# A change to a kernel

A Trainium2 kernel in Tile. Each change is traced through the code before it is run; then its result is given, and at the end why.

## The inputs

From the reference program:

~~~python
D_MODEL = 2048
BATCH = 1
SEQ = 256
DEPTH = 1
LRU_WIDTH = D_MODEL
LRU_HEADS = 16
LRU_HEAD_DIM = LRU_WIDTH // LRU_HEADS
CONV_W = 4
LRU_C = 8.0
HEAD_DIM = 128
N_Q_HEADS = 16
N_KV_HEADS = 4
GQA_GROUP = N_Q_HEADS // N_KV_HEADS
WINDOW = 128
ATTN_WIDTH = N_Q_HEADS * HEAD_DIM
KV_WIDTH = N_KV_HEADS * HEAD_DIM
N_BRANCHES = 2
C_IN = 2 * LRU_WIDTH + ATTN_WIDTH + 2 * KV_WIDTH + N_BRANCHES * D_MODEL
SPLITS = tuple(np.cumsum([LRU_WIDTH, LRU_WIDTH, ATTN_WIDTH, KV_WIDTH, KV_WIDTH]).tolist())
FFN_HIDDEN = int(math.ceil(8 * D_MODEL / 3 / 256) * 256)
N_MOD = 6
EPS = 1e-6
kernel_name = "hybrid_rglru_swa_sink_adaln_block"
_drawn_inputs = setup_inputs
def setup_inputs(seed: int = 0) -> dict:
    key = jax.random.key(seed)
    ks = jax.random.split(key, 24)
    f32 = jnp.float32
    def nrm(k, shape, scale):
        return jax.random.normal(k, shape, f32) * scale
    a0 = jax.random.uniform(ks[11], (DEPTH, LRU_WIDTH), f32, 0.9, 0.999)
    p0 = a0 ** (1.0 / LRU_C)
    lru_lambda = jnp.log(p0) - jnp.log1p(-p0)
    return {
        "x": nrm(ks[0], (BATCH, SEQ, D_MODEL), 1.0),
        "c": nrm(ks[1], (BATCH, D_MODEL), 1.0),
        "ada_w": nrm(ks[2], (DEPTH, D_MODEL, N_MOD * D_MODEL), D_MODEL ** -0.5),
        "ada_b": nrm(ks[3], (DEPTH, N_MOD * D_MODEL), 0.01),
        "norm1_g": 1.0 + nrm(ks[4], (DEPTH, D_MODEL), 0.02),
        "w_in": nrm(ks[5], (DEPTH, D_MODEL, C_IN), D_MODEL ** -0.5),
        "b_in": nrm(ks[6], (DEPTH, C_IN), 0.01),
        "conv_w": nrm(ks[7], (DEPTH, CONV_W, LRU_WIDTH), CONV_W ** -0.5),
        "conv_b": nrm(ks[8], (DEPTH, LRU_WIDTH), 0.01),
        "lru_wa": nrm(ks[9], (DEPTH, LRU_HEADS, LRU_HEAD_DIM, LRU_HEAD_DIM), LRU_HEAD_DIM ** -0.5),
        "lru_ba": nrm(ks[10], (DEPTH, LRU_WIDTH), 0.01),
        "lru_wx": nrm(ks[12], (DEPTH, LRU_HEADS, LRU_HEAD_DIM, LRU_HEAD_DIM), LRU_HEAD_DIM ** -0.5),
        "lru_bx": nrm(ks[13], (DEPTH, LRU_WIDTH), 0.01),
        "lru_lambda": lru_lambda,
        "sinks": nrm(ks[14], (DEPTH, N_Q_HEADS), 0.5),
        "w_lru_out": nrm(ks[15], (DEPTH, LRU_WIDTH, D_MODEL), LRU_WIDTH ** -0.5),
        "w_attn_out": nrm(ks[16], (DEPTH, ATTN_WIDTH, D_MODEL), ATTN_WIDTH ** -0.5),
        "w_o": nrm(ks[17], (DEPTH, D_MODEL, D_MODEL), D_MODEL ** -0.5),
        "norm2_g": 1.0 + nrm(ks[18], (DEPTH, D_MODEL), 0.02),
        "w_ffn_in": nrm(ks[19], (DEPTH, D_MODEL, 2 * FFN_HIDDEN), D_MODEL ** -0.5),
        "w_ffn_out": nrm(ks[20], (DEPTH, FFN_HIDDEN, D_MODEL), FFN_HIDDEN ** -0.5),
        "final_g": 1.0 + nrm(ks[21], (D_MODEL,), 0.02),
    }
def setup_inputs(seed=0):
    import zlib
    import numpy as np
    out = dict(_drawn_inputs(seed))
    spreads = {}
    factors = {'ada_b': 2.782,
     'norm1_g': 4.259,
     'b_in': 4.816,
     'conv_b': 5.821,
     'lru_ba': 40.35,
     'lru_bx': 27.97,
     'sinks': 7.97,
     'norm2_g': 4.583,
     'final_g': 7.701}
    for name, (base, spread) in spreads.items():
        noise = np.random.default_rng([zlib.crc32(name.encode()), seed]).standard_normal(out[name].shape)
        drawn = base * np.exp(spread * noise) if base else spread * noise
        out[name] = __import__('jax').numpy.asarray(drawn.astype(out[name].dtype))
    for name, factor in factors.items():
        out[name] = (out[name] * factor).astype(out[name].dtype)
    return out
~~~

## The kernel

This version passes the check below. Parts that the changes do not touch are left out, as marked.

~~~python
import math
from contextlib import ExitStack
import concourse.bass as bass
import concourse.tile as tile
from concourse import mybir
from concourse.masks import make_identity
from concourse._compat import with_exitstack
F32 = mybir.dt.float32
F32R = mybir.dt.float32r
AF = mybir.ActivationFunctionType
ALU = mybir.AluOpType
AX = mybir.AxisListType
PSUM = bass.MemoryType.PSUM
P = 128
D = 2048
S = 256
NK = D // P
HID = 5632
NH = HID // P
EPS = 1e-6
NEG = -1.0e30
QK = 128 ** -0.5
CH = 1024
V_C, V_N1, V_N2 = 0, 16, 32
V_BIN = 48
V_CW = V_BIN + 88
V_CB = V_CW + 64
V_BA, V_BX, V_LAM = V_CB + 16, V_CB + 32, V_CB + 48
V_ADA = V_CB + 64
V_SINK = V_ADA + 96
NV = V_SINK + 16
SL_U, SL_LG, SL_Q, SL_K, SL_V, SL_GL, SL_GA = 0, 4, 8, 12, 13, 14, 18
ADA_L = (2, 4, 3, 5)
PIECES = ((0, 3), (3, 7), (7, 11), (11, 16))
AHEAD, N_HI, N_LO, N_ADA, N_B4 = 6, 4, 3, 3, 24
SLACK = 1.5
T_PE, T_DVE, T_ACT = 2.62 / 1024, 1.13 / 1024, 0.95 / 1024
@with_exitstack
def hybrid_layer(
    ctx: ExitStack, tc, vecs, x_t, ada_s, ada_l, w_in, bv_row, lru_w, w_lru, w_att, w_o,
    w_f1, w_f2a, w_f2b, w_f2c, fg_row, out,
):
    nc = tc.nc
    ctx.enter_context(tc.manual_schedule())
    const = ctx.enter_context(tc.tile_pool(name="const", bufs=1))
    wp = ctx.enter_context(tc.tile_pool(name="wp", bufs=1))
    hp = ctx.enter_context(tc.tile_pool(name="hp", bufs=2))
    bp = ctx.enter_context(tc.tile_pool(name="bp", bufs=N_B4))
    ap_ = ctx.enter_context(tc.tile_pool(name="ap", bufs=1))
    sp = ctx.enter_context(tc.tile_pool(name="sp", bufs=2))
    ps_w = ctx.enter_context(tc.tile_pool(name="ps_w", bufs=4, space=PSUM))
    ps_m = ctx.enter_context(tc.tile_pool(name="ps_m", bufs=4, space=PSUM))
    dp = ctx.enter_context(tc.tile_pool(name="dp", bufs=1, space=bass.MemoryType.DRAM))
    used = {"b4": 0, "m": 0}
    room = {"b4": N_B4 - 2, "m": 4}
    def free(b4=0, m=0):
        used["b4"] -= b4
        used["m"] -= m
    def b4(name, dt=F32, shape=(4, S)):
        used["b4"] += 1
        return bp.tile([P, *shape], dt, tag="b4", name=name)
    def wtile(name):
        return ps_w.tile([P, 2, S], F32, tag="w", name=name)
    def mtile(name):
        used["m"] += 1
        return ps_m.tile([P, 512], F32, tag="m", name=name)
    def f32(ap):
        return ap.bitcast(F32)
    def rows(t):
        return slice(t * P, (t + 1) * P)
    vec = const.tile([P, NV], F32, name="vec")
    nc.sync.dma_start(vec, vecs)
    def load_x(name):
        ts = []
        for q in range(4):
            t = b4(f"{name}{q}")
            nc.sync.dma_start(t, x_t[:, 4 * q:4 * q + 4, :])
            ts.append(t)
        return ts
    xT = load_x("xT")
    cact = const.tile([P, NK], F32, name="cact")
    nc.scalar.activation(cact, vec[:, V_C:V_C + NK], AF.Silu)
    ident = const.tile([P, P], F32, name="ident")
    make_identity(nc, ident)
    ones = const.tile([P, P], F32, name="ones")
    nc.vector.memset(ones, 1.0)
    mask = const.tile([P, 256], F32, name="mask")
# ... lines 88 to 92 left out
    nc.gpsimd.affine_select(
        out=mask[:, P:256], in_=mask[:, P:256], compare_op=ALU.is_ge, fill=NEG, base=0,
        pattern=[[-1, P]], channel_multiplier=1,
    )
    eps_t = const.tile([P, 1], F32, name="eps_t")
    nc.vector.memset(eps_t, EPS)
    clock = {"pe": 0.0, "dve": 0.0, "act": 0.0}
    def charge(dve=0.0, act=0.0):
        clock["dve"] = max(clock["dve"], clock["pe"]) + dve
        clock["act"] = max(clock["act"], clock["pe"]) + act
    posts = []
    sides = []
    def run_posts():
        for g in list(posts):
            try:
                charge(*next(g))
            except StopIteration:
                posts.remove(g)
    class Side:
        def __init__(self, gen, most=1):
            self.gen, self.most = gen, most
            self.cost = next(gen)
        def fits(self):
            c = self.cost
            return all(n == 0 or used[k] + n <= room[k] for k, n in zip(("b4", "m"), c[2:4])) and (len(c) < 5 or c[4]())
        def advance(self):
            if self.cost is None or not self.fits():
                return False
            charge(*self.cost[:2])
            self.cost = next(self.gen, None)
            return True
        def finish(self):
            while self.advance():
                pass
            assert self.cost is None
    def run_sides(end):
        for s in sides:
            for _ in range(s.most):
                if s.cost is None:
                    break
                if (
                    max(clock["dve"], clock["pe"]) + s.cost[0] > end + SLACK
                    or max(clock["act"], clock["pe"]) + s.cost[1] > end + SLACK
                    or not s.advance()
                ):
                    break
    items = []
    live = {}
    at = {"load": 0, "hi": 0, "lo": 0}
    def do_load(i):
        src, cols = items[i][0], items[i][1]
        raw = wp.tile([P, CH], F32, tag="raw", name=f"raw{i}", bufs=AHEAD - 1)
        nc.sync.dma_start(raw[:, :cols], src)
        live[i] = [raw, None, None]
    def do_hi(i):
        cols, keep = items[i][1], items[i][4]
        if keep:
            hi = b4(f"hi{i}", F32R, (CH,))
        else:
            hi = wp.tile([P, CH], F32R, tag="hi", name=f"hi{i}", bufs=N_HI)
        nc.scalar.copy(hi[:, :cols], live[i][0][:, :cols])
        charge(0, cols * T_ACT)
        live[i][1] = hi
    def do_lo(i):
        cols, keep = items[i][1], items[i][4]
        if keep:
            lo = b4(f"lo{i}", F32R, (CH,))
        else:
            lo = wp.tile([P, CH], F32R, tag="lo", name=f"lo{i}", bufs=N_LO)
        raw, hi = live[i][0], live[i][1]
        nc.vector.tensor_tensor(lo[:, :cols], raw[:, :cols], f32(hi[:, :cols]), op=ALU.subtract)
        charge(cols * T_DVE, 0)
        live[i][2] = lo
        live[i][0] = None
    def upto(what, fn, n):
        while at[what] < min(n, len(items)):
            fn(at[what])
            at[what] += 1
    def step(i):
        _, cols, mm, post, _, weight = items[i]
        end = clock["pe"] + cols * T_PE * weight
        run_posts()
        upto("load", do_load, i + AHEAD)
        upto("hi", do_hi, i + N_HI)
        upto("lo", do_lo, i + N_LO)
        _, hi, lo = live.pop(i)
        mm(hi, lo)
        run_sides(end)
        clock["pe"] = end
        if post is not None:
            posts.append(post())
    def mm3(ps, l, r, start, stop):
        (lh, ll), (rh, rl) = l, r
        nc.tensor.matmul(ps, lhsT=lh, rhs=rh, start=start, stop=False, skip_group_check=True)
        nc.tensor.matmul(ps, lhsT=lh, rhs=rl, start=False, stop=False, skip_group_check=True)
        nc.tensor.matmul(ps, lhsT=ll, rhs=rh, start=False, stop=stop, skip_group_check=True)
    def add_slab(slab, name, act, k0, k1, post, in_rows=False, before=None):
        banks = []
        def products(a, b):
            def go(hi, lo):
                if a == k0:
                    if before is not None:
                        before()
                    banks.extend(wtile(f"{name}_{k0}_{i}") for i in range(2))
                for kt in range(a, b):
                    first, last = kt == k0, kt == k1 - 1
                    ah, al = act(kt)
                    c0 = (kt - a) * 512
                    if in_rows:
                        w = (hi[:, c0:c0 + 512], lo[:, c0:c0 + 512])
                        for t in range(2):
                            mm3(
                                banks[t].rearrange("p j n -> p (j n)"), (ah[:, rows(t)], al[:, rows(t)]), w, first, last
                            )
                    else:
                        for f in range(4):
                            cs = slice(c0 + f * P, c0 + (f + 1) * P)
                            mm3(
                                banks[f // 2][:, f % 2, :], (hi[:, cs], lo[:, cs]), (ah, al), first and f % 2 == 0, last
                            )
            return go
        for a in range(k0, k1, 2):
            b = min(a + 2, k1)
            items.append((
                slab[:, a * 512:b * 512], (b - a) * 512, products(a, b), (lambda: post(banks)) if b == k1 else None,
                False, 1,
            ))
    modc = const.tile([P, 6, NK], F32, name="modc")
    def add_bias(m, cols, n, k0):
        dst = modc[:, m, k0:k0 + n]
        vb = V_ADA + m * NK + k0
        nc.vector.tensor_tensor(dst, cols, vec[:, vb:vb + n], op=ALU.add)
        if m in (1, 4):
            g = (V_N1 if m == 1 else V_N2) + k0
            nc.vector.scalar_tensor_tensor(dst, dst, 1.0, vec[:, g:g + n], op0=ALU.add, op1=ALU.mult)
    def col_sums(pa, n, name):
        cols = mtile(name)
        for f in range(n):
            nc.tensor.matmul(
                cols[:, f:f + 1], lhsT=pa[:, f * P:(f + 1) * P], rhs=ones[:, 0:1],
                start=f == 0, stop=True, skip_group_check=True,
            )
        return cols
    def ada_dot(src, w, name, bufs=N_ADA, tags=("araw",) * N_ADA):
        n = NK * w // CH
        src = src.rearrange("(c p n) -> c p n", p=P, n=CH)
        got = []
        def fetch(c):
            tag = tags[c % bufs]
            raw = wp.tile([P, CH], F32, tag=tag, name=f"{name}_{c}", bufs=N_ADA if tag == "araw" else AHEAD - 1)
            nc.sync.dma_start(raw, src[c])
            got.append(raw)
        yield 0, 0
        for c in range(bufs - 1):
            fetch(c)
        yield CH * T_DVE, 0
        pa = ap_.tile([P, 2048], F32, tag="pal", name=name)[:, :w]
        for c in range(n):
            if c + bufs - 1 < n:
                fetch(c + bufs - 1)
            raw, c0 = got[c], 0
            while c0 < CH:
                kt, w0 = divmod(c * CH + c0, w)
                m = min(CH - c0, w - w0)
                r, p = raw[:, c0:c0 + m], pa[:, w0:w0 + m]
                if kt == 0:
                    nc.vector.tensor_scalar(p, r, cact[:, 0:1], None, op0=ALU.mult)
                else:
                    nc.vector.scalar_tensor_tensor(p, r, cact[:, kt:kt + 1], p, op0=ALU.mult, op1=ALU.add)
                c0 += m
            got[c] = None
            if c < n - 1:
                yield CH * T_DVE, 0
        yield 0, 0, 0, 1
        return pa
    h_hi = hp.tile([P, NK, S], F32R, tag="h", name="h_hi")
    h_lo = hp.tile([P, NK, S], F32R, tag="h", name="h_lo")
    hact = lambda kt: (h_hi[:, kt, :], h_lo[:, kt, :])
    normed = {}
    def x_norm(q, rx):
        nc.vector.tensor_tensor(xT[q], xT[q], rx.unsqueeze(1).broadcast_to([P, 4, S]), op=ALU.mult)
        normed[q] = True
    FIRST = N_ADA + AHEAD - 1, ("raw",) * (AHEAD - 1) + ("araw",) * N_ADA
    def ada_start(i):
        k0, k1 = PIECES[i]
        n = k1 - k0
        pa = yield from ada_dot(ada_s[k0 * 2 * P * D:k1 * 2 * P * D], 2 * n * P, f"as{i}", *(FIRST if i == 0 else ()))
        cols = col_sums(pa, 2 * n, f"mc{i}")
        qs = [q for q in range(k0 // 4, (k1 - 1) // 4 + 1) if q not in normed]
        yield 0.2 + 1.13 * len(qs), 0
        add_bias(1, cols[:, 0:n], n, k0)
        add_bias(0, cols[:, n:2 * n], n, k0)
        free(m=1)
        for q in qs:
            x_norm(q, rx)
        for k in range(k0, k1, 2):
            yield 0, 0.7 * min(2, k1 - k)
            ts_ = []
            for kt in range(k, min(k + 2, k1)):
                tj = sp.tile([P, S], F32, tag="t2", name=f"hx{kt}")
                nc.scalar.activation(
                    tj, xT[kt // 4][:, kt % 4, :], AF.Identity,
                    bias=modc[:, 0, kt:kt + 1], scale=modc[:, 1, kt:kt + 1],
                )
                nc.scalar.copy(h_hi[:, kt, :], tj)
                ts_.append((kt, tj))
            yield 0.33 * len(ts_), 0
            for kt, tj in ts_:
                nc.vector.tensor_tensor(h_lo[:, kt, :], tj, f32(h_hi[:, kt, :]), op=ALU.subtract)
    START = [s + g for g in range(4) for s in (SL_U, SL_LG)] + [SL_K, SL_V] + list(range(SL_Q, SL_Q + 4))
    ready = set()
    acc = {}
    def start_post(i, s):
        def post(banks):
            if i == 0:
                acc[s] = b4(f"acc{s}")
            a = acc[s]
            if i > 0:
                for b in range(2):
                    a2 = a[:, 2 * b:2 * b + 2, :]
                    nc.vector.tensor_tensor(a2, banks[b], a2, op=ALU.add)
                yield 1.2, 0
            elif s == SL_V:
                for b in range(2):
                    nc.vector.tensor_tensor(
                        a[:, 2 * b:2 * b + 2, :], banks[b], bvb.rearrange("p (j n) -> p j n", n=S), op=ALU.add
                    )
                yield 1.2, 0
            else:
                for f in range(4):
                    v = V_BIN + 4 * s + f
                    nc.scalar.activation(a[:, f, :], banks[f // 2][:, f % 2, :], AF.Identity, bias=vec[:, v:v + 1])
                yield 0, 1.6
            if i == 0 and s == SL_V:
                free(b4=1)
            if i == len(PIECES) - 1:
                ready.add(s)
        return post
    start_sides = {}
    def piece_ready(i):
        def before():
            start_sides[i].finish()
            sides[:] = [s for s in sides if s is not start_sides[i]]
            if i + 1 < len(PIECES):
                start_sides[i + 1] = Side(ada_start(i + 1), 2)
                sides.insert(0, start_sides[i + 1])
            else:
                free(b4=4)
                sides.extend([*mix, ada_mid])
        return before
# ... lines 343 to 349 left out
    def ada_vec(m):
        pa = yield from ada_dot(ada_l[ADA_L.index(m)], D, f"al{m}")
        if m != 5:
            cols = col_sums(pa, NK, f"mcl{m}")
            yield 0.2, 0
            add_bias(m, cols[:, 0:NK], NK, 0)
            free(m=1)
            return
        for c in range(4):
            if c:
                yield 0.8, 0
            dgs = []
            for j in range(4):
                b = V_ADA + m * NK + 4 * c + j
                dg = sp.tile([P, P], F32, tag="dg", name=f"dg{c}{j}", bufs=4)
                nc.vector.tensor_scalar(dg, ident, vec[:, b:b + 1], None, op0=ALU.mult)
                dgs.append(dg)
            yield 0, 0, 0, 1
            pb = mtile(f"pb{c}")
            cs = slice(c * 512, (c + 1) * 512)
            nc.tensor.matmul(pb, lhsT=ones, rhs=pa[:, cs], start=True, stop=False, skip_group_check=True)
            for j in range(4):
                nc.tensor.matmul(
                    pb[:, j * P:(j + 1) * P], lhsT=ones, rhs=dgs[j], start=False, stop=True, skip_group_check=True
                )
            yield 0, 0.55
            nc.scalar.copy(pa[:, cs], pb)
            free(m=1)
        bcs[m] = pa
    def chain(ms):
        for m in ms:
            yield from ada_vec(m)
    nsp = const.tile([P, NK], F32, name="nsp")
    psp = const.tile([P, NK], F32, name="psp")
    def decay():
        lam = vec[:, V_LAM:V_LAM + NK]
        e_ = sp.tile([P, NK], F32, tag="sm", name="e_")
        z_ = sp.tile([P, NK], F32, tag="sm2", name="z_")
        w_ = sp.tile([P, NK], F32, tag="sm3", name="w_")
        yield 0.2, 0
        nc.vector.tensor_scalar(e_, lam, -1.0, None, op0=ALU.mult)
        nc.vector.tensor_tensor(z_, e_, lam, op=ALU.max)
        yield 0, 1.5
        nc.scalar.activation(z_, z_, AF.Exp, scale=-1.0)
        yield 1, 0
        nc.vector.tensor_scalar(w_, z_, 2.0, None, op0=ALU.add)
        nc.vector.reciprocal(w_, w_)
        nc.vector.tensor_tensor(z_, z_, w_, op=ALU.mult)
        nc.vector.tensor_tensor(w_, z_, z_, op=ALU.mult)
        nc.vector.memset(nsp, 1.0 / 19.0)
        for n in (17, 15, 13, 11, 9, 7, 5, 3, 1):
            if n in (15, 9, 3):
                yield 1, 0
            nc.vector.tensor_tensor(nsp, nsp, w_, op=ALU.mult)
            nc.vector.tensor_scalar(nsp, nsp, 1.0 / n, None, op0=ALU.add)
        yield 1, 0
        nc.vector.tensor_tensor(nsp, nsp, z_, op=ALU.mult)
        nc.vector.tensor_scalar(e_, e_, 0.0, None, op0=ALU.max)
        nc.vector.scalar_tensor_tensor(psp, nsp, 2.0, e_, op0=ALU.mult, op1=ALU.add)
        nc.vector.tensor_scalar(nsp, psp, -8.0, None, op0=ALU.mult)
        nc.vector.tensor_scalar(psp, psp, 8.0, None, op0=ALU.mult)
    y_hi, y_lo = {}, {}
    def lru(g):
        yield 0, 0, 4, 0, lambda: {SL_U + g, SL_LG + g, "decay"} <= ready
        u, gate = acc[SL_U + g], acc[SL_LG + g]
        lw = b4(f"lw{g}", F32, (2, 4, P))
        uc, r, ig = b4(f"uc{g}"), b4(f"r{g}"), b4(f"ig{g}")
        nc.sync.dma_start(lw, lru_w[g])
        for j in range(4):
            if j % 2 == 0:
                yield 2.4, 0
            h = 4 * g + j
            cw = lambda k: vec[:, V_CW + 16 * k + h:V_CW + 16 * k + h + 1]
            nc.vector.tensor_scalar(
                uc[:, j, :], u[:, j, :], cw(3), vec[:, V_CB + h:V_CB + h + 1], op0=ALU.mult, op1=ALU.add
            )
            for k in range(3):
                d = 3 - k
                nc.vector.scalar_tensor_tensor(
                    uc[:, j, d:], u[:, j, :S - d], cw(k), uc[:, j, d:], op0=ALU.mult, op1=ALU.add
                )
        waiting = []
        def sigmoids():
            for ps, dst, i, vb in waiting:
                for j in range(2):
                    h = 4 * g + 2 * i + j
                    nc.scalar.activation(dst[:, 2 * i + j, :], ps[:, j, :], AF.Sigmoid, bias=vec[:, vb + h:vb + h + 1])
            waiting.clear()
            free(m=2)
        for i in range(2):
# ... lines 440 to 442 left out
            for w, dst, vb in ((0, r, V_BA), (1, ig, V_BX)):
                ps = mtile(f"lr{g}{w}{i}").rearrange("p (j n) -> p j n", n=S)
                for j in range(2):
# ... lines 446 to 448 left out
                    )
                waiting.append((ps, dst, i, vb))
        free(b4=1)
        yield 0, 1.4
# ... lines 453 to 463 left out
        yield 1.13, 0
        nc.vector.scalar_tensor_tensor(b2, b2, 1.0, r, op0=ALU.add, op1=ALU.mult)
        yield 0, 2.3
        nc.scalar.activation(b2, b2, AF.Sqrt)
# ... lines 468 to 471 left out
        for j in range(4):
            nc.vector.tensor_tensor_scan(uc[:, j, :], a[:, j, :], ig[:, j, :], 0.0, op0=ALU.mult, op1=ALU.add)
        nc.vector.tensor_tensor(uc, uc, gate, op=ALU.mult)
        free(b4=5)
# ... lines 476 to 478 left out
        yield 1.13, 0
        nc.vector.tensor_tensor(yl, uc, f32(yh), op=ALU.subtract)
        free(b4=1)
        y_hi[g], y_lo[g] = yh, yl
    at_hi, at_lo = {}, {}
    def attention(g):
        yield 0, 0, 3, 0, lambda: {SL_Q + g, SL_K, SL_V} <= ready
        qT, kT = acc[SL_Q + g], acc[SL_K]
        vt = acc[SL_V].rearrange("p (t a) n -> p t (a n)", t=2)
        oh, ol = b4(f"oh{g}", F32R), b4(f"ol{g}", F32R)
        sink = vec[:, V_SINK + 4 * g:V_SINK + 4 * g + 4]
        for blk in range(2):
            nkeys = P * (blk + 1)
# ... lines 492 to 495 left out
            for i in range(4 // per):
                ps = mtile(f"s{g}{blk}{i}").rearrange("p (j n) -> p j n", n=nkeys)
                for j in range(per):
                    nc.tensor.matmul(
                        ps[:, j, :], lhsT=qT[:, i * per + j, blk * P:(blk + 1) * P], rhs=kT[:, g, :nkeys],
                        start=j == 0, stop=True, skip_group_check=True,
                    )
                pss.append(ps)
            yield 0.6 * (blk + 1), 0
            if blk == 1:
# ... lines 506 to 508 left out
            for i, ps in enumerate(pss):
                nc.vector.scalar_tensor_tensor(
                    sc[:, i * per:(i + 1) * per, :], ps, QK, mk.unsqueeze(1).broadcast_to([P, per, nkeys]),
                    op0=ALU.mult, op1=ALU.add,
                )
            mx = sp.tile([P, 4], F32, tag="mx", name=f"mx{g}{blk}")
            nm = sp.tile([P, 4], F32, tag="nm", name=f"nm{g}{blk}")
            den = sp.tile([P, 4], F32, tag="den", name=f"den{g}{blk}")
            es = sp.tile([P, 4], F32, tag="es", name=f"es{g}{blk}")
# ... lines 518 to 526 left out
            yield 0.8 + 0.3 * blk, 0
            nc.vector.tensor_tensor(den, den, es, op=ALU.add)
            nc.vector.reciprocal(den, den)
            for j in range(4):
                nc.vector.tensor_scalar(sc[:, j, :], sc[:, j, :], den[:, j:j + 1], None, op0=ALU.mult)
            yield 0, 0, 0, blk + 1
            pts, pTs = [], []
            for kb in range(blk + 1):
                pt = mtile(f"pt{g}{blk}{kb}")
                for j in range(4):
                    nc.tensor.transpose(pt[:, j * P:(j + 1) * P], sc[:, j, kb * P:(kb + 1) * P], ident)
                pts.append(pt)
            yield 0, 0.55 * (blk + 1)
            for kb in range(blk + 1):
                pT = sp.tile([P, 512], F32, tag="t2", name=f"pT{g}{blk}{kb}")
                nc.scalar.copy(pT, pts[kb])
                pTs.append(pT)
            free(m=blk + 1)
            yield 0, 0, 0, 1
# ... lines 546 to 551 left out
            nc.scalar.copy(oh[:, :, dst], pov)
            yield 0.6, 0
            nc.vector.tensor_tensor(ol[:, :, dst], pov, f32(oh[:, :, dst]), op=ALU.subtract)
            free(m=1)
        free(b4=2)
        at_hi[g], at_lo[g] = oh, ol
    def mixers(gs):
        if gs[0] == 0:
            yield from decay()
            ready.add("decay")
        for g in gs:
            yield from lru(g)
        for g in gs:
            yield from attention(g)
    gl, ga, m_hi, m_lo = {}, {}, {}, {}
    def gate_post(s, i, to):
        def post(banks):
            dst = b4(f"gate{s}")
            for f in range(4):
                b = V_BIN + 4 * s + f
                nc.scalar.activation(dst[:, f, :], banks[f // 2][:, f % 2, :], AF.Sigmoid, bias=vec[:, b:b + 1])
            to[i] = dst
            yield 0, 1.8
        return post
    def lru_post(s):
        def post(banks):
            if s == 3:
                free(b4=8)
            for i in range(2):
                a2 = gl[s][:, 2 * i:2 * i + 2, :]
                nc.vector.tensor_tensor(a2, banks[i], a2, op=ALU.mult)
            yield 1.2, 0
        return post
    def att_post(s):
        def post(banks):
            for i in range(2):
                a2 = ga[s][:, 2 * i:2 * i + 2, :]
                nc.vector.tensor_tensor(a2, banks[i], a2, op=ALU.mult)
            yield 1.2, 0
            nc.vector.tensor_tensor(ga[s], ga[s], gl[s], op=ALU.add)
            yield 1.13, 0
            mh = b4(f"mh{s}", F32R)
            nc.scalar.copy(mh, ga[s])
            yield 0, 0.95
            ml = b4(f"ml{s}", F32R)
            nc.vector.tensor_tensor(ml, ga[s], f32(mh), op=ALU.subtract)
            m_hi[s], m_lo[s] = mh, ml
            free(b4=2)
            yield 1.13, 0
        return post
    def force(g):
        return mix[g % 2].advance() or mix[1 - g % 2].advance()
    def of(his, los, until=None):
        def act(kt):
            g = kt // 4
            while until is not None and g not in los:
                assert until(g), (used, [x.cost for x in mix])
            while until is None and g not in los:
                run_posts()
            return his[kt // 4][:, kt % 4, :], los[kt // 4][:, kt % 4, :]
        return act
    for i in range(4):
        add_slab(w_in[SL_GL + i], f"wgl{i}", hact, 0, NK, gate_post(SL_GL + i, i, gl))
    yact = of(y_hi, y_lo, lambda g: force(g))
    aact = of(at_hi, at_lo, lambda g: force(g))
    for s in range(4):
        add_slab(w_lru[s], f"wl{s}", yact, 0, NK, lru_post(s))
# ... lines 619 to 622 left out
    x1d = dp.tile([S, D], F32, name="x1d")
    x1T, second = [], {}
    def o_post(s):
        def post(banks):
            if s == 0:
                x1T.extend(load_x("x1T"))
                second["fs"] = b4("fs2")
            if s == 3:
                second["banks"] = banks
                return
            yield 0, 0
            for f in range(4):
                xf = x1T[s][:, f, :]
                nc.vector.scalar_tensor_tensor(
                    xf, banks[f // 2][:, f % 2, :], modc[:, 2, 4 * s + f:4 * s + f + 1], xf,
                    op0=ALU.mult, op1=ALU.add,
                )
            yield 1.3, 0
            sq = b4(f"sq{s}")
            nc.scalar.activation(sq, x1T[s], AF.Square)
            yield 0, 0.95
            nc.vector.tensor_reduce(second["fs"][:, s, :], sq.rearrange("p k s -> p s k"), axis=AX.X, op=ALU.add)
            yield 1.14, 0
        return post
    mact = of(m_hi, m_lo)
    def x_first():
        ada_mid.finish()
    for s in range(4):
        add_slab(w_o[s], f"wo{s}", mact, 0, NK, o_post(s), before=x_first if s == 3 else None)
    def rows_of(s, t):
        pt = mtile(f"ptx{s}{t}")
        for j in range(4):
            nc.tensor.transpose(pt[:, j * P:(j + 1) * P], x1T[s][:, j, rows(t)], ident)
        return pt
    def rows_out(s, t, pt):
        xr = b4(f"xr{s}{t}", F32, (512,))
        nc.scalar.copy(xr, pt)
        nc.sync.dma_start(x1d[rows(t), s * 512:(s + 1) * 512], xr)
        free(b4=1, m=1)
    h2 = {}
    def second_norm():
        sides[:] = [ada_ffn]
        run_posts()
        while posts:
            run_posts()
        banks, fs = second["banks"], second["fs"]
        hh = h2["hi"] = hp.tile([P, NK, S], F32R, tag="h", name="h2_hi")
        hl = h2["lo"] = hp.tile([P, NK, S], F32R, tag="h", name="h2_lo")
        ps = mtile("r2_ps")[:, 0:S]
        pts = [rows_of(0, 0)]
        for s in range(3):
            nc.tensor.matmul(ps, lhsT=ones, rhs=fs[:, s, :], start=s == 0, stop=False, skip_group_check=True)
        sq = b4("sq3")
        for f in range(4):
            xf = x1T[3][:, f, :]
            nc.vector.scalar_tensor_tensor(
                xf, banks[f // 2][:, f % 2, :], modc[:, 2, 12 + f:13 + f], xf, op0=ALU.mult, op1=ALU.add
            )
            nc.scalar.activation(sq[:, f, :], xf, AF.Square)
        pts.append(rows_of(0, 1))
        for f in range(4):
            nc.tensor.matmul(ps, lhsT=ones, rhs=sq[:, f, :], start=False, stop=f == 3, skip_group_check=True)
        r2 = b4("r2")[:, 0, :]
        nc.scalar.activation(r2, ps, AF.Sqrt, bias=eps_t, scale=1.0 / D)
        nc.vector.reciprocal(r2, r2)
        free(m=1)
        for t in range(2):
            rows_out(0, t, pts[t])
        todo = [(s, t) for s in range(1, 4) for t in range(2)]
        def h2_pair(k):
            for kt in (k, k + 1):
                xk = x1T[kt // 4][:, kt % 4, :]
                sh = modc[:, 3, kt:kt + 1]
                tj = sp.tile([P, S], F32, tag="t2", name=f"h2x{kt}")
                nc.vector.scalar_tensor_tensor(tj, xk, modc[:, 4, kt:kt + 1], r2, op0=ALU.mult, op1=ALU.mult)
                nc.scalar.activation(hh[:, kt, :], tj, AF.Identity, bias=sh)
                nc.vector.scalar_tensor_tensor(
                    hl[:, kt, :], tj, sh, f32(hh[:, kt, :]), op0=ALU.add, op1=ALU.subtract
                )
        def rest():
            for k in range(4, NK, 2):
                h2_pair(k)
                if todo:
                    st = todo.pop(0)
                    rows_out(*st, rows_of(*st))
                yield 1.33, 1.4
        for st in todo[:2]:
            rows_out(*st, rows_of(*st))
        del todo[:2]
        h2_pair(0)
        h2_pair(2)
        charge(2.7, 2)
        posts.append(rest())
    h2act = lambda kt: (h2["hi"][:, kt, :], h2["lo"][:, kt, :])
    f_hi, f_lo, silu = {}, {}, {}
    def gate_f_post(s):
        def post(banks):
            sg = silu[s] = b4(f"sg{s}")
            for i in range(2):
                nc.scalar.activation(sg[:, 2 * i:2 * i + 2, :], banks[i], AF.Silu)
            yield 0, 1.1
        return post
    def up_f_post(s):
        def post(banks):
            sg = silu.pop(s)
            for i in range(2):
                a2 = sg[:, 2 * i:2 * i + 2, :]
                nc.vector.tensor_tensor(a2, banks[i], a2, op=ALU.mult)
            yield 1.2, 0
            fh = b4(f"fh{s}", F32R)
            nc.scalar.copy(fh, sg)
            yield 0, 0.95
            fl = b4(f"fl{s}", F32R)
            nc.vector.tensor_tensor(fl, sg, f32(fh), op=ALU.subtract)
            f_hi[s], f_lo[s] = fh, fl
            yield 1.13, 0
# ... lines 739 to 744 left out
    def last_first():
        ada_ffn.finish()
        x2 = fin["x2"] = hp.tile([P, 2, D], F32, tag="h", name="x2")
        fin["fg"] = hp.tile([P, D], F32, tag="h", name="fgb")
        fin["ss"] = const.tile([P, 2, 4], F32, name="ss3")
        for n in range(3):
            for t in range(2):
                pool, tag = ((ps_w, "w"), (ps_m, "m"))[n // 2]
                fin[t, n] = pool.tile([P, 512], F32, tag=tag, name=f"pf{t}{n}")
    def fetch_last():
        yield 0, 0
        nc.sync.dma_start(fin["fg"], fg_row.partition_broadcast(P))
        for t in range(2):
            yield 0, 0
            nc.sync.dma_start(fin["x2"][:, t, :], x1d[rows(t), :])
    def out_products(jobs, t2=(0, 1), hold=None, after=None):
        def go(hi, lo):
            if hold is not None:
                hold.extend((hi, lo, j) for j in jobs)
# ... lines 764 to 781 left out
    def residual(t, n):
        x2, ds_ = fin["x2"][:, t, n * 512:(n + 1) * 512], slice(n * 512, (n + 1) * 512)
        y = sp.tile([P, 512], F32, tag="t2", name=f"y{t}{n}")
        nc.vector.tensor_tensor(y, fin[t, n], bcs[5][:, ds_], op=ALU.mult)
        nc.vector.tensor_tensor(x2, y, x2, op=ALU.add)
        yield
        nc.scalar.activation(y, x2, AF.Square, accum_out=fin["ss"][:, t, n:n + 1])
    def first_blocks():
        for n in range(3):
            for t in range(2):
                g = residual(t, n)
                next(g)
                yield 1.2, 0
                next(g, None)
                yield 0, 0.7
        for t in range(2):
            x2 = fin["x2"][:, t, :3 * 512]
            nc.vector.tensor_tensor(x2, x2, fin["fg"][:, :3 * 512], op=ALU.mult)
            yield 1.7, 0
    for kt in range(0, NH, 2):
        for i in range(2):
            items.append((w_f2a[kt + i], CH, out_products([(kt + i, 0, 0), (kt + i, 1, 512)]), None, False, 1))
        items.append((
            w_f2b[kt // 2], CH, out_products([(kt, 2, 0), (kt + 1, 2, 512)]),
            first_blocks if kt == NH - 2 else None, False, 1,
        ))
    N_HOLD = 4
    held = []
    def finish(t):
        for _ in residual(t, 3):
            pass
        st = sp.tile([P, 1], F32, tag="st", name=f"st3{t}")
        nc.vector.tensor_reduce(st, fin["ss"][:, t, :], axis=AX.X, op=ALU.add)
        r = sp.tile([P, 1], F32, tag="r3", name=f"r3{t}")
        nc.scalar.activation(r, st, AF.Sqrt, bias=eps_t, scale=1.0 / D)
        nc.vector.reciprocal(r, r)
        x2, fg, o = fin["x2"][:, t, :], fin["fg"], out[rows(t), :]
        nc.scalar.activation(x2[:, :1024], x2[:, :1024], AF.Copy, scale=r)
        nc.sync.dma_start(o[:, :1024], x2[:, :1024])
        nc.vector.scalar_tensor_tensor(x2[:, 1536:], x2[:, 1536:], r, fg[:, 1536:], op0=ALU.mult, op1=ALU.mult)
        nc.vector.tensor_scalar(x2[:, 1024:1536], x2[:, 1024:1536], r, None, op0=ALU.mult)
        nc.sync.dma_start(o[:, 1024:], x2[:, 1024:])
    def last_rows():
        for hi, lo, j in held:
            out_products([j], (1,))(hi, lo)
    for kt in range(0, NH, 2):
        late = kt >= NH - 2 * N_HOLD
        items.append((
            w_f2c[kt // 2], CH,
            out_products(
                [(kt, 3, 0), (kt + 1, 3, 512)], (0,) if late else (0, 1), held if late else None,
                last_rows if kt == NH - 2 else None,
            ),
            None, late, 0.5 if late else 1,
        ))
    mix = [Side(mixers((0, 2))), Side(mixers((1, 3)))]
    ada_mid, ada_ffn = Side(chain((2, 4, 3)), 2), Side(chain((5,)))
    bvb = b4("bvb", F32, (512,))
    first = Side(ada_start(0))
    def stages(n):
        for _ in range(n):
            first.advance()
    stages(4)
    sqx = []
    for q in range(4):
        sq = b4(f"sqx{q}")
        nc.scalar.activation(sq, xT[q], AF.Square)
        sqx.append(sq)
    rx_ps = mtile("rx_ps")[:, 0:S]
    for kt in range(NK):
        nc.tensor.matmul(rx_ps, lhsT=ones, rhs=sqx[kt // 4][:, kt % 4, :], start=kt == 0, stop=kt == NK - 1)
    rx = const.tile([P, S], F32, name="rx")
    nc.scalar.activation(rx, rx_ps, AF.Sqrt, bias=eps_t, scale=1.0 / D)
    free(b4=4, m=1)
    stages(5)
    nc.vector.reciprocal(rx, rx)
    x_norm(0, rx)
    stages(3)
    upto("load", do_load, AHEAD - 1)
    nc.sync.dma_start(bvb, bv_row.partition_broadcast(P))
    upto("hi", do_hi, N_HI - 1)
    first.finish()
    start_sides[0] = first
    clock.update(pe=0.0, dve=0.0, act=0.0)
    for i in range(len(items)):
        step(i)
    finish(0)
    finish(1)
def _layout(i):
    import numpy as np
    f = lambda n: np.asarray(i[n])
    col = lambda v: v.reshape(-1, P).T
    def slabs(w):
        n = w.shape[1] // 512
        return w.reshape(NK, P, n, 512).transpose(2, 1, 0, 3).reshape(n, P, NK * 512)
    def pairs(w):
        return w.reshape(NH // 2, 2, P, 512).transpose(0, 2, 1, 3).reshape(NH // 2, P, CH)
    ada_w, ada_b = f("ada_w")[0], f("ada_b")[0]
    vecs = np.concatenate(
# ... lines 881 to 886 left out
    def loads(w):
        return w.reshape(NK, P, -1).transpose(1, 0, 2).reshape(P, -1, CH).transpose(1, 0, 2).ravel()
    start = [loads(ada_w.reshape(D, 6, NK, P)[:, [1, 0], k0:k1].reshape(D, -1)) for k0, k1 in PIECES]
    later = np.stack([loads(ada_w[:, m * D:(m + 1) * D]) for m in ADA_L])
    lru = np.stack([f("lru_wa")[0], f("lru_wx")[0]]).reshape(2, 4, 4, P, P).transpose(1, 3, 0, 2, 4)
    w2 = f("w_ffn_out")[0]
    made = {
# ... lines 894 to 901 left out
def kernel(**inputs):
# ... lines 903 to 906 left out
    for name, a in _layout(inputs).items():
        arrays[f"in_{name}_dram"] = a
        args.append(
            nc.dram_tensor(f"in_{name}_dram", a.shape, mybir.dt.from_np(a.dtype), kind="ExternalInput").ap()
        )
    args.append(nc.dram_tensor("out_dram", (S, D), F32, kind="ExternalOutput").ap())
# ... lines 913 to 917 left out
~~~

## The check

Each version is built for the chip and then run in the instruction-level simulator with its race detector on. The run must end, and the outputs must be finite and agree with the reference within bounds. A version can fail by a data race, a semaphore race, a deadlock, NaN or inf, wrong values, a read of memory that it has not written, or a refusal by the build. The simulator fills memory that was never written with NaN and refuses most reads of bytes that still belong to an earlier tile. Tile gives a tile its slot at its first write; tiles of one tag take their slots in the order in which the code first writes them, while other ready work may be reordered; a deadlock over slots is found when the kernel is built. The race detector takes semaphore waits and drains, with what follows from them, as order. Queue order serves between TensorE's matmuls and transposes, except in the row-tile case below; on another engine it does not order a compute instruction's write after an earlier compute instruction's read, whatever the distance. It also counts as data races, when nothing orders them, two engines on one PSUM bank and 32-partition quadrant, reads included; two matmuls from different row tiles of one tiling mode into one bank and quadrant; and two Pool instructions in which different Q7 cores both read or both write the same 16 partitions, the cores being counted from each operand's start partition. A wait on an engine's compute instruction covers its earlier compute instructions. Most reads of SBUF or PSUM bytes last written under another tensor's name are refused, padding included.

## Change 1, to the kernel above

~~~diff
--- before.py
+++ after.py
@@ -34,7 +34,7 @@
 PIECES = ((0, 3), (3, 7), (7, 11), (11, 16))
 AHEAD, N_HI, N_LO, N_ADA, N_B4 = 6, 4, 3, 3, 24
 SLACK = 1.5
-T_PE, T_DVE, T_ACT = 2.62 / 1024, 1.13 / 1024, 0.95 / 1024
+T_PE, T_DVE, T_ACT, T_DMA = 2.62 / 1024, 1.13 / 1024, 0.95 / 1024, 1.46 / 1024
 @with_exitstack
 def hybrid_layer(
     ctx: ExitStack, tc, vecs, x_t, ada_s, ada_l, w_in, bv_row, lru_w, w_lru, w_att, w_o,
@@ -96,10 +96,13 @@
     )
     eps_t = const.tile([P, 1], F32, name="eps_t")
     nc.vector.memset(eps_t, EPS)
-    clock = {"pe": 0.0, "dve": 0.0, "act": 0.0}
+    clock = {"pe": 0.0, "dve": 0.0, "act": 0.0, "dma": 0.0}
     def charge(dve=0.0, act=0.0):
         clock["dve"] = max(clock["dve"], clock["pe"]) + dve
         clock["act"] = max(clock["act"], clock["pe"]) + act
+    def load_time(cols):
+        clock["dma"] = max(clock["dma"], clock["pe"]) + cols * T_DMA
+        return clock["dma"] + 2
     posts = []
     sides = []
     def run_posts():
@@ -122,19 +125,19 @@
             self.cost = next(self.gen, None)
             return True
         def finish(self):
-            while self.advance():
-                pass
-            assert self.cost is None
+            while self.cost is not None:
+                if not self.advance():
+                    clock["pe"] += 1
     def run_sides(end):
         for s in sides:
             for _ in range(s.most):
                 if s.cost is None:
                     break
-                if (
-                    max(clock["dve"], clock["pe"]) + s.cost[0] > end + SLACK
-                    or max(clock["act"], clock["pe"]) + s.cost[1] > end + SLACK
-                    or not s.advance()
-                ):
+                if max(clock["dve"], clock["pe"]) + s.cost[0] > end + SLACK:
+                    if s.fits():
+                        return
+                    break
+                if max(clock["act"], clock["pe"]) + s.cost[1] > end + SLACK or not s.advance():
                     break
     items = []
     live = {}
@@ -143,7 +146,7 @@
         src, cols = items[i][0], items[i][1]
         raw = wp.tile([P, CH], F32, tag="raw", name=f"raw{i}", bufs=AHEAD - 1)
         nc.sync.dma_start(raw[:, :cols], src)
-        live[i] = [raw, None, None]
+        live[i] = [raw, None, None, load_time(cols)]
     def do_hi(i):
         cols, keep = items[i][1], items[i][4]
         if keep:
@@ -151,8 +154,9 @@
         else:
             hi = wp.tile([P, CH], F32R, tag="hi", name=f"hi{i}", bufs=N_HI)
         nc.scalar.copy(hi[:, :cols], live[i][0][:, :cols])
+        clock["act"] = max(clock["act"], live[i][3])
         charge(0, cols * T_ACT)
-        live[i][1] = hi
+        live[i][1], live[i][3] = hi, clock["act"]
     def do_lo(i):
         cols, keep = items[i][1], items[i][4]
         if keep:
@@ -161,8 +165,9 @@
             lo = wp.tile([P, CH], F32R, tag="lo", name=f"lo{i}", bufs=N_LO)
         raw, hi = live[i][0], live[i][1]
         nc.vector.tensor_tensor(lo[:, :cols], raw[:, :cols], f32(hi[:, :cols]), op=ALU.subtract)
+        clock["dve"] = max(clock["dve"], live[i][3])
         charge(cols * T_DVE, 0)
-        live[i][2] = lo
+        live[i][2], live[i][3] = lo, clock["dve"]
         live[i][0] = None
     def upto(what, fn, n):
         while at[what] < min(n, len(items)):
@@ -170,12 +175,13 @@
             at[what] += 1
     def step(i):
         _, cols, mm, post, _, weight = items[i]
-        end = clock["pe"] + cols * T_PE * weight
         run_posts()
         upto("load", do_load, i + AHEAD)
         upto("hi", do_hi, i + N_HI)
         upto("lo", do_lo, i + N_LO)
-        _, hi, lo = live.pop(i)
+        _, hi, lo, t = live.pop(i)
+        clock["pe"] = max(clock["pe"], t)
+        end = clock["pe"] + cols * T_PE * weight
         mm(hi, lo)
         run_sides(end)
         clock["pe"] = end
@@ -241,16 +247,18 @@
             tag = tags[c % bufs]
             raw = wp.tile([P, CH], F32, tag=tag, name=f"{name}_{c}", bufs=N_ADA if tag == "araw" else AHEAD - 1)
             nc.sync.dma_start(raw, src[c])
-            got.append(raw)
+            got.append((raw, load_time(CH)))
+        def there(c):
+            return lambda: got[c][1] < clock["pe"] + 1.5
         yield 0, 0
         for c in range(bufs - 1):
             fetch(c)
-        yield CH * T_DVE, 0
+        yield CH * T_DVE, 0, 0, 0, there(0)
         pa = ap_.tile([P, 2048], F32, tag="pal", name=name)[:, :w]
         for c in range(n):
             if c + bufs - 1 < n:
                 fetch(c + bufs - 1)
-            raw, c0 = got[c], 0
+            raw, c0 = got[c][0], 0
             while c0 < CH:
                 kt, w0 = divmod(c * CH + c0, w)
                 m = min(CH - c0, w - w0)
@@ -262,7 +270,7 @@
                 c0 += m
             got[c] = None
             if c < n - 1:
-                yield CH * T_DVE, 0
+                yield CH * T_DVE, 0, 0, 0, there(c + 1)
         yield 0, 0, 0, 1
         return pa
     h_hi = hp.tile([P, NK, S], F32R, tag="h", name="h_hi")
@@ -381,7 +389,7 @@
             yield from ada_vec(m)
     nsp = const.tile([P, NK], F32, name="nsp")
     psp = const.tile([P, NK], F32, name="psp")
-    def decay():
+    def decay(_):
         lam = vec[:, V_LAM:V_LAM + NK]
         e_ = sp.tile([P, NK], F32, tag="sm", name="e_")
         z_ = sp.tile([P, NK], F32, tag="sm2", name="z_")
@@ -408,6 +416,7 @@
         nc.vector.scalar_tensor_tensor(psp, nsp, 2.0, e_, op0=ALU.mult, op1=ALU.add)
         nc.vector.tensor_scalar(nsp, psp, -8.0, None, op0=ALU.mult)
         nc.vector.tensor_scalar(psp, psp, 8.0, None, op0=ALU.mult)
+        ready.add("decay")
     y_hi, y_lo = {}, {}
     def lru(g):
         yield 0, 0, 4, 0, lambda: {SL_U + g, SL_LG + g, "decay"} <= ready
@@ -482,7 +491,7 @@
         y_hi[g], y_lo[g] = yh, yl
     at_hi, at_lo = {}, {}
     def attention(g):
-        yield 0, 0, 3, 0, lambda: {SL_Q + g, SL_K, SL_V} <= ready
+        yield 0, 0, 3, 0, lambda: len(y_hi) == 4
         qT, kT = acc[SL_Q + g], acc[SL_K]
         vt = acc[SL_V].rearrange("p (t a) n -> p t (a n)", t=2)
         oh, ol = b4(f"oh{g}", F32R), b4(f"ol{g}", F32R)
@@ -555,14 +564,9 @@
             free(m=1)
         free(b4=2)
         at_hi[g], at_lo[g] = oh, ol
-    def mixers(gs):
-        if gs[0] == 0:
-            yield from decay()
-            ready.add("decay")
-        for g in gs:
-            yield from lru(g)
-        for g in gs:
-            yield from attention(g)
+    def mixers(todo):
+        for f, g in todo:
+            yield from f(g)
     gl, ga, m_hi, m_lo = {}, {}, {}, {}
     def gate_post(s, i, to):
         def post(banks):
@@ -600,7 +604,7 @@
             yield 1.13, 0
         return post
     def force(g):
-        return mix[g % 2].advance() or mix[1 - g % 2].advance()
+        return any([m.advance() for m in mix])
     def of(his, los, until=None):
         def act(kt):
             g = kt // 4
@@ -669,9 +673,9 @@
         hh = h2["hi"] = hp.tile([P, NK, S], F32R, tag="h", name="h2_hi")
         hl = h2["lo"] = hp.tile([P, NK, S], F32R, tag="h", name="h2_lo")
         ps = mtile("r2_ps")[:, 0:S]
-        pts = [rows_of(0, 0)]
         for s in range(3):
             nc.tensor.matmul(ps, lhsT=ones, rhs=fs[:, s, :], start=s == 0, stop=False, skip_group_check=True)
+        pts = [rows_of(0, 0), rows_of(0, 1)]
         sq = b4("sq3")
         for f in range(4):
             xf = x1T[3][:, f, :]
@@ -679,7 +683,6 @@
                 xf, banks[f // 2][:, f % 2, :], modc[:, 2, 12 + f:13 + f], xf, op0=ALU.mult, op1=ALU.add
             )
             nc.scalar.activation(sq[:, f, :], xf, AF.Square)
-        pts.append(rows_of(0, 1))
         for f in range(4):
             nc.tensor.matmul(ps, lhsT=ones, rhs=sq[:, f, :], start=False, stop=f == 3, skip_group_check=True)
         r2 = b4("r2")[:, 0, :]
@@ -688,30 +691,39 @@
         free(m=1)
         for t in range(2):
             rows_out(0, t, pts[t])
-        todo = [(s, t) for s in range(1, 4) for t in range(2)]
-        def h2_pair(k):
-            for kt in (k, k + 1):
+        for t in range(2):
+            rows_out(1, t, rows_of(1, t))
+        def scaled(p):
+            for kt in (2 * p, 2 * p + 1):
                 xk = x1T[kt // 4][:, kt % 4, :]
-                sh = modc[:, 3, kt:kt + 1]
-                tj = sp.tile([P, S], F32, tag="t2", name=f"h2x{kt}")
-                nc.vector.scalar_tensor_tensor(tj, xk, modc[:, 4, kt:kt + 1], r2, op0=ALU.mult, op1=ALU.mult)
-                nc.scalar.activation(hh[:, kt, :], tj, AF.Identity, bias=sh)
+                nc.vector.scalar_tensor_tensor(xk, xk, modc[:, 4, kt:kt + 1], r2, op0=ALU.mult, op1=ALU.mult)
+        def high(p):
+            for kt in (2 * p, 2 * p + 1):
+                nc.scalar.activation(
+                    hh[:, kt, :], x1T[kt // 4][:, kt % 4, :], AF.Identity, bias=modc[:, 3, kt:kt + 1]
+                )
+        def low(p):
+            for kt in (2 * p, 2 * p + 1):
                 nc.vector.scalar_tensor_tensor(
-                    hl[:, kt, :], tj, sh, f32(hh[:, kt, :]), op0=ALU.add, op1=ALU.subtract
+                    hl[:, kt, :], x1T[kt // 4][:, kt % 4, :], modc[:, 3, kt:kt + 1], f32(hh[:, kt, :]),
+                    op0=ALU.add, op1=ALU.subtract,
                 )
         def rest():
-            for k in range(4, NK, 2):
-                h2_pair(k)
-                if todo:
-                    st = todo.pop(0)
-                    rows_out(*st, rows_of(*st))
+            pts = []
+            for p in range(NK // 2):
+                if p < 4:
+                    rows_out(2 + p // 2, p % 2, rows_of(2 + p // 2, p % 2))
+                for stage, ahead in ((low, 1), (scaled, 3), (high, 2)):
+                    if p + ahead < NK // 2:
+                        stage(p + ahead)
                 yield 1.33, 1.4
-        for st in todo[:2]:
-            rows_out(*st, rows_of(*st))
-        del todo[:2]
-        h2_pair(0)
-        h2_pair(2)
-        charge(2.7, 2)
+        scaled(0)
+        high(0)
+        low(0)
+        scaled(1)
+        high(1)
+        scaled(2)
+        charge(3.5, 1.6)
         posts.append(rest())
     h2act = lambda kt: (h2["hi"][:, kt, :], h2["lo"][:, kt, :])
     f_hi, f_lo, silu = {}, {}, {}
@@ -834,7 +846,8 @@
             ),
             None, late, 0.5 if late else 1,
         ))
-    mix = [Side(mixers((0, 2))), Side(mixers((1, 3)))]
+    todo = iter([(decay, 0)] + [(f, g) for f in (lru, attention) for g in range(4)])
+    mix = [Side(mixers(todo)) for _ in range(2)]
     ada_mid, ada_ffn = Side(chain((2, 4, 3)), 2), Side(chain((5,)))
     bvb = b4("bvb", F32, (512,))
     first = Side(ada_start(0))
~~~

### Trace

1. The hunks, in order.
 - `T_DMA` is a new constant of 1.46/1024 per column.
 - `clock` gains "dma", and `load_time(cols)` advances it and returns that time plus 2.
 - `Side.finish` now loops, adding 1 to `clock["pe"]` whenever `advance()` refuses. `run_sides` returns early when a DVE-bound side fits.
 - `do_load`, `do_hi`, `do_lo` and `step` carry a fourth entry of `live[i]`, a time. No tile is altered.
 - `ada_dot` keeps `(raw, load_time(CH))` in `got` and yields a fifth cost element, `there(c)`. This touches the order of tags "raw" (5 slots) and "araw" (3 slots).
 - `decay(_)` adds "decay" to `ready` itself. `attention` waits for `len(y_hi) == 4`. `mixers` share one iterator, and `force` advances both sides.
 - `second_norm` moves `rows_of(0, 1)`, adds `rows_of(1, t)` and replaces `h2_pair` by `scaled`, `high` and `low`, which scale `x1T` in place. It touches tag "m" banks, tag "b4" and tag "h".
 - `mix` is built from `todo`.

2. `live[i]` shapes. `do_load` stores four entries, and `step` unpacks `_, hi, lo, t`. `do_hi` sets entries 1 and 3, and `do_lo` sets 2 and 3 and clears 0. For items 0, 3 and the last, load precedes hi and hi precedes lo, because `upto` runs with AHEAD 6, N_HI 4, N_LO 3. The entries match.

3. `second_norm` in place: can a transpose for `x1d` read scaled data? `rows_of(0, t)` and `rows_of(1, t)` are issued before `scaled(0)`. In `rest`, p=0 issues `rows_of(2, 0)`, then `scaled(3)` on kt 6, 7, which lie in `x1T[1]`. p=1 issues `rows_of(2, 1)`, then `scaled(4)` on kt 8, 9 in `x1T[2]`. p=3 issues `rows_of(3, 1)`, then `scaled(6)` on kt 12, 13 in `x1T[3]`. Every transpose of a tile precedes its first scaling.

4. Stage order of the same code. Before `rest()` starts: `scaled` 0, 1, 2, `high` 0, 1, `low` 0. p=0 does `low(1)`, `scaled(3)`, `high(2)`. p=4 does `low(5)`, `scaled(7)`, `high(6)`. p=6 does `low(7)` after `high(7)` at p=5. Each `high` follows its `scaled`, and each `low` its `high`. The value is still round(x·g·r2 + shift) and its remainder. Operands are SBUF fp32 on VectorE and ScalarE, with `[P, 1]` scalars. Up to four "m" banks are requested (`r2_ps`, two of `rows_of(0, ·)`, then one of `rows_of(1, ·)`), each with its reader traced before the next reuse.

5. `attention` no longer tests `SL_Q + g`, `SL_K`, `SL_V`. Can all four lrus finish before the last Q slab? Piece 3 runs 14 slabs of three items, and six slabs follow LG 3: 18 steps, about 39 µs by `T_PE`. Of that, DVE spends about 17 on `lo` and 7 on posts, leaving about 15. One lru shows at least 4.8 for the convolution and several passes of 1.13. Four lrus plus decay should need more DVE time than piece 3 spares, so the lrus should end later than Q 3. Part of `lru` is left out, so this stays a small doubt, not a fault.

6. `mixers(todo)`: the first `Side` takes `(decay, 0)` and the second `(lru, 0)`, each stopping at its first yield. lru 0 waits for "decay" in `ready`, which `decay` adds at its end. Two generators pull from a plain list iterator, so each job is taken once. Since attention follows all lrus, `force` during the `w_lru` slabs cannot be starved by attention tiles.

7. `there(c)` in the prologue. `first = Side(ada_start(0))` stops at `yield 0, 0`. `stages(4)` calls `advance` four times.
 - The first call has a two-element cost, so `fits` holds. It runs `for c in range(bufs - 1): fetch(c)`. For piece 0, `FIRST` gives `bufs` = 3 + 6 − 1 = 8, so fetches 0 to 6 are issued. Chunks 0–4 take tag "raw" and 5–6 take "araw".
 - Each fetch calls `load_time(1024)` with `clock["pe"]` = 0.0: dma goes 1.46, 2.92, and so on. `got[0][1]` = 1.46 + 2 = 3.46.
 - The next cost is `CH * T_DVE, 0, 0, 0, there(0)`, which asks 3.46 < 0.0 + 1.5. This is false.
 `fits` ends with `(len(c) < 5 or c[4]())`, so `advance` returns False on calls 2, 3 and 4.

8. Does anything move `clock["pe"]` before the next attempts? Only `step`, `Side.finish` and the later `clock.update` write it; `charge` writes "dve" and "act". The prologue up to `first.finish()` calls none of the three. So `stages(5)` and `stages(3)` do nothing either. Before the change those twelve advances carried the side through chunk 10: advance k handles chunk k − 2 and fetches chunk k + 5, so all 12 chunks (16 × 768 / 1024 = 12) had been fetched by advance 6.

9. What is now issued ahead of the remaining fetches? `upto("load", do_load, AHEAD - 1)` traces `raw0` to `raw4`, five tiles of tag "raw" with `bufs=AHEAD - 1` = 5. The first five "raw" tiles are chunks 0–4 of `as0`, so `raw0`–`raw4` are the next five in writing order and take the slots those chunks release. Next `do_hi` copies items 0–2. Then `first.finish()` adds to `clock["pe"]` until `there(0)` holds and resumes the side.

10. Is that alone a cycle? `raw0` waits for chunk 0 to be consumed by DVE. That read is traced later, but on DVE, and needs only `as0_0`, `cact` and `pa`. The ScalarE copies `hi0`–`hi2` wait meanwhile, and DVE needs nothing from them. Sync then issues `raw0`–`raw4` as DVE frees chunks 0–4. No cycle yet.

11. The next "raw" use: with `tags[c % bufs]` and `bufs` 8, chunk 7 is "araw" and chunks 8–11 are "raw" again. Chunk 8 is fetched while chunk 1 is handled, inside `first.finish()`. Its slot must come from `raw0`–`raw4`. `raw0` is read by `do_hi(0)` and by `do_lo(0)`, `tensor_tensor(lo[...], raw[...], f32(hi...))`. `do_lo(0)` is traced only in `step(0)`, after `first.finish()` returns, and none of `raw1`–`raw4` has its `lo` earlier.

12. Closing the loop: the DMA of `as0_8` waits for the release of a slot of `raw0`–`raw4`; that release waits for a `lo` on VectorE. The `lo` stands in VectorE's queue behind the `scalar_tensor_tensor` on chunk 8, which waits for the DMA of `as0_8`. ScalarE, VectorE and GpSimd queues are strict FIFO by the Trainium skill's PSUM page, and `tc.manual_schedule()` is in force. If other ready work were moved, `lo0` could run, but `step(0)` needs more: its matmuls read `h_hi` and `h_lo`, and tags "raw", "hi" and "lo" keep the traced order. The code's own order puts four chunks (8–11) ahead of every `lo`, so the cycle stands.

13. Other prologue effects: the `finish` loop itself ends in Python, since each refusal adds 1 to "pe" and `there` becomes true; the "m" count is 0 after `free(b4=4, m=1)`. `clock.update` does not reset "dma", which only delays model time. Neither is a fault.

14. Weighing: steps 2–4 and 6 close, and step 5 leaves a slight doubt about values. Steps 7–12 give a fault at the very start: with the prologue stages refused, five weight loads fill tag "raw" before the ada chunks that share it, and their release lies behind those chunks. The forecast is a slot deadlock, found when the kernel is built.

Verdict before the run: it deadlocks (chance of passing: 6 in 100).

### Result

The version deadlocked.

~~~text
DeadlockException: Deadlock detected!
Tile as0_8_187 (needed by I-188, InstDMACopy from kernel.py::249) is waiting for a slot of tag 'raw' of pool 'wp' (bufs=5); all of that tag's slots are held by raw0_165, raw1_167, raw2_169, raw3_171, raw4_173.
If the tiles on a line above must be live at the same time, raise bufs= for their tag or give some of them another tag.
  line 926, in kernel: with tile.TileContext(nc) as tc:
~~~

## Trying a fix

Steps 7 to 12 already found this: `as0_8` is chunk 8 of `ada_start(0)`, and `raw0` to `raw4` hold the five slots of tag 'raw' because `there(0)` refuses inside `stages`. The repair tried here lets those prologue advances happen while keeping `there` for the side work.

~~~diff
--- before.py
+++ after.py
@@ -854,5 +854,6 @@
     def stages(n):
         for _ in range(n):
-            first.advance()
+            while not first.advance():
+                clock["pe"] += 1
     stages(4)
     sqx = []
~~~

Twelve advances now really happen, so chunks 8 to 11 take their 'raw' slots before `raw0` to `raw4`, as in the passing kernel. The loop ends: thirteen advances precede the bank request, and no tile count blocks earlier ones. The model clock is shifted, since "dma" is not reset; `step(0)` moves "pe" up to it. The remaining risk is a hidden fault in the later side order, such as attention starting early, or a count that refuses. Chance of passing: 80 in 100.

The patched version passed the check.

The run confirms that letting the prologue advances happen cures the slot deadlock; the patched version was not run on a chip. The loop in `stages` still asks `there(c)` and raises only the modelled "pe", so chunks 0 to 10 are handled ahead of `raw0`, as before the change. It adds no order beyond that and gives up no part of the change. The pass also meets the forecast's worry about a count that refuses.

## Why change 1 failed

By Tile's rule, tiles of one tag get their slots in the order in which the code first writes them, and a waiting tile needs a slot whose holder's uses can end without it. Before the change no advance in the prologue asked about the modelled time, so the twelve calls in `stages` fetched every chunk of `ada_start(0)` ahead of the weight loads, which share tag "raw" with chunks 0 to 4 and 8 to 11.

On a chip. The build stops while the instructions are being ordered, so no program exists and nothing reaches a chip.

The trace in hindsight. Steps 7 to 12 decided it. `lo0` reads only `raw0` and `hi0`, so had it been moved ahead it would have released `raw0` to chunk 8. In this kernel the traced order on VectorE closes the cycle at chunk 8. Step 8's "advance k handles chunk k − 2 and fetches chunk k + 5" recounts correctly, with chunk 11 fetched at advance 6.

Step 1 is wrong that `second_norm` "adds `rows_of(1, t)`": the code before the change already issued both through `todo[:2]`, at the same place. Its list of tags also leaves out "t2", whose `h2x` tiles the change removes. Neither bears on the deadlock.

Step 5 rested on estimated times and on the left-out part of `lru`. The patched version keeps `len(y_hi) == 4` and passes, which settles that doubt for this order.

To carry over. When a gate that can refuse is added to a staged generator, check every caller that advances it a fixed number of times, and recount which tiles of a shared tag are then first written before the ones it skipped.
